# A change to a kernel

A Trainium2 kernel in Tile. Each change is traced through the code before it is run; then its result is given, and at the end why.

## The inputs

From the reference program:

~~~python
D_MODEL = 1024
BATCH = 1
SEQ = 512
DEPTH = 1
DEC_BATCH = 1
DEC_SEQ = 1024
PAST_LEN = 128
MIX_WIDTH = D_MODEL
ATT_WIDTH = MIX_WIDTH // 2
LRU_WIDTH = MIX_WIDTH - ATT_WIDTH
N_ATT_HEADS = 4
HEAD_DV = ATT_WIDTH // N_ATT_HEADS
HEAD_DK = HEAD_DV // 2
QK_WIDTH = N_ATT_HEADS * 2 * HEAD_DK
N_LRU_BLOCKS = 8
LRU_BLOCK = LRU_WIDTH // N_LRU_BLOCKS
CONV_W = 4
CONV_PAD_L = 2
RG_C = 8.0
D_FF = ((8 * D_MODEL // 3 + 255) // 256) * 256
IN_WIDTH = 2 * QK_WIDTH + ATT_WIDTH + 2 * LRU_WIDTH
Q_BLOCK = 128
NORM_EPS = 1e-6
kernel_name = "hymba_diffattn_rglru_encoder"
_drawn_inputs = setup_inputs
def setup_inputs(seed: int = 0) -> dict:
    key = jax.random.key(seed)
    ks = jax.random.split(key, 24)
    f32 = jnp.float32
    nrm = lambda k, shape, s: jax.random.normal(k, shape, f32) * s
    a8 = jax.random.uniform(ks[12], (DEPTH, 2, LRU_WIDTH), f32, 0.9, 0.999)
    a = a8 ** (1.0 / RG_C)
    lru_lambda = jnp.log(a) - jnp.log1p(-a)
    return {
        "x_prompt": nrm(ks[0], (BATCH, SEQ, D_MODEL), 1.0),
        "x_sample": nrm(ks[1], (DEC_BATCH, DEC_SEQ, D_MODEL), 1.0),
        "norm_mix": 1.0 + nrm(ks[2], (DEPTH, D_MODEL), 0.02),
        "w_in": nrm(ks[3], (DEPTH, D_MODEL, IN_WIDTH), D_MODEL ** -0.5),
        "conv_w": nrm(ks[4], (DEPTH, CONV_W, LRU_WIDTH), CONV_W ** -0.5),
        "conv_b": nrm(ks[5], (DEPTH, LRU_WIDTH), 0.02),
        "w_rg": nrm(ks[6], (DEPTH, 2, N_LRU_BLOCKS, LRU_BLOCK, LRU_BLOCK), LRU_BLOCK ** -0.5),
        "b_rg": nrm(ks[7], (DEPTH, 2, LRU_WIDTH), 0.02),
        "w_ig": nrm(ks[8], (DEPTH, 2, N_LRU_BLOCKS, LRU_BLOCK, LRU_BLOCK), LRU_BLOCK ** -0.5),
        "b_ig": nrm(ks[9], (DEPTH, 2, LRU_WIDTH), 0.02),
        "lru_lambda": lru_lambda,
        "lambda_q1": nrm(ks[10], (DEPTH, HEAD_DK), 0.1),
        "lambda_k1": nrm(ks[11], (DEPTH, HEAD_DK), 0.1),
        "lambda_q2": nrm(ks[13], (DEPTH, HEAD_DK), 0.1),
        "lambda_k2": nrm(ks[14], (DEPTH, HEAD_DK), 0.1),
        "subln_g": 1.0 + nrm(ks[15], (DEPTH, HEAD_DV), 0.02),
        "w_out": nrm(ks[16], (DEPTH, MIX_WIDTH, D_MODEL), MIX_WIDTH ** -0.5),
        "norm_ffn": 1.0 + nrm(ks[17], (DEPTH, D_MODEL), 0.02),
        "w_gate": nrm(ks[18], (DEPTH, D_MODEL, D_FF), D_MODEL ** -0.5),
        "w_up": nrm(ks[19], (DEPTH, D_MODEL, D_FF), D_MODEL ** -0.5),
        "w_down": nrm(ks[20], (DEPTH, D_FF, D_MODEL), D_FF ** -0.5),
        "norm_final": 1.0 + nrm(ks[21], (D_MODEL,), 0.02),
    }
def setup_inputs(seed=0):
    import zlib
    import numpy as np
    out = dict(_drawn_inputs(seed))
    spreads = {}
    factors = {'b_rg': 64.0,
     'b_ig': 45.076,
     'lambda_q1': 8.0,
     'lambda_k2': 2.803,
     'subln_g': 5.597,
     'norm_ffn': 4.578,
     'norm_final': 7.557}
    for name, (base, spread) in spreads.items():
        noise = np.random.default_rng([zlib.crc32(name.encode()), seed]).standard_normal(out[name].shape)
        drawn = base * np.exp(spread * noise) if base else spread * noise
        out[name] = __import__('jax').numpy.asarray(drawn.astype(out[name].dtype))
    for name, factor in factors.items():
        out[name] = (out[name] * factor).astype(out[name].dtype)
    return out
~~~

## The kernel

This version passes the check below.

~~~python
from contextlib import ExitStack
import numpy as np
import concourse.bass as bass
import concourse.bacc as bacc
import concourse.tile as tile
from concourse import mybir
from concourse.bass_utils import run_bass_kernel_spmd
F32 = mybir.dt.float32
F32R = mybir.dt.float32r
F16 = mybir.dt.float16
AF = mybir.ActivationFunctionType
ALU = mybir.AluOpType
PSUM = bass.MemoryType.PSUM
DRAM = bass.MemoryType.DRAM
P = 128
D = 1024
KC = D // P
SEQ_P = 512
SEQ_S = 1024
BLK = 512
NH = 4
DK = 64
NF = 2816 // P
EPS = 1e-6
LAM_INIT = 0.2
HALF = (P, BLK)
GELU_C = 0.7978845608028654
GELU_A = 0.044715
TABW = 1920
SLOPES = [2.0 ** (-8.0 * (h + 1) / NH) for h in range(NH)]
C_MIX, C_FFN, C_FIN, C_CW, C_CB, C_BR, C_BI, C_LAM, C_SUB = 0, 8, 16, 24, 40, 44, 52, 60, 68
NPAR = 69
N_RAW, AHEAD, CUT, G_P, G_S = 3, 2, 20, 1, 2
A1, A2, A3, A4, A5, A6, A7 = 120, 20, 0.6, 0.2, 200, 20, 250
def advance(main, total, *sides):
    done = 0.0
    debt = [0.0] * len(sides)
    for cost in main:
        done += cost
        for i, (gen, share, lo, hi) in enumerate(sides):
            while debt[i] < share * min(max((done / total - lo) / (hi - lo), 0.0), 1.0):
                try:
                    debt[i] += next(gen)
                except StopIteration:
                    debt[i] = float("inf")
def drain(gen):
    for _ in gen:
        pass
def build(tc, io, es):
    nc = tc.nc
    V, A, T = nc.vector, nc.scalar, nc.tensor
    def pool(stack, name, bufs=1, **kw):
        return stack.enter_context(tc.tile_pool(name=name, bufs=bufs, **kw))
    cp = pool(es, "const")
    smp = pool(es, "small", 2)
    dram = pool(es, "dram", 1, space=DRAM)
    rings = {}
    def ring(stack, name, bufs, side="left"):
        p = pool(stack, name, bufs, side=side)
        rings[name] = lambda shape, n, dt=F32: p.tile(list(shape), dt, name=n, tag=name)
    def small(n, name, bufs=2):
        return smp.tile([P, n], F32, name=name, tag=name, bufs=bufs)
    banks = {}
    def psum(stack, **bufs):
        for name, n in bufs.items():
            banks[name] = pool(stack, "ps_" + name, n, space=PSUM)
    def bank(name, tag):
        return banks[tag].tile([P, BLK], F32, name=name, tag=tag)
    def bank2(name, shape):
        return banks["sc"].tile(shape, F32, name=name, tag="sc")
    ring(es, "raw", N_RAW)
    ring(es, "main", 17)
    tabs = [dram.tile([P, TABW], F16, name=f"tab{h}") for h in range(NH)]
    par = cp.tile([P, NPAR], F32, name="par")
    nc.scalar.dma_start(par, io["par"])
    ident = cp.tile([P, P], F32, name="ident")
    nc.scalar.dma_start(ident, io["ident"])
    onesq = cp.tile([P, P], F32, name="onesq")
    V.memset(onesq, 1.0)
    ones = onesq[:, 0:1]
    neglam = cp.tile([P, 1], F32, name="neglam")
    subg = cp.tile([P, 1], F32, name="subg")
    hb = cp.tile([P, 16], F32, name="hb")
    n4sp = cp.tile([P, 8], F32, name="n4sp")
    p4sp = cp.tile([P, 8], F32, name="p4sp")
    def split(h, l, src):
        A.copy(h, src)
        V.tensor_tensor(l, src, h.bitcast(F32), ALU.subtract)
    def constants():
        for i in range(2):
            w = TABW // 2
            d32 = rings["att"]([P, w], "d32")
            nc.scalar.dma_start(d32, io["dist"][:, i * w:(i + 1) * w])
            for hd in range(NH):
                d16 = rings["att"]([P, w], "d16", F16)
                A.mul(d16, d32, -8.0 * SLOPES[hd])
                nc.sync.dma_start(tabs[hd][:, i * w:(i + 1) * w], d16)
        lv = rings["att"]([P, 4, DK], "lv")
        nc.scalar.dma_start(lv, io["lvec"])
        pr = rings["att"]([P, 2, DK], "pr")
        V.tensor_tensor(pr, lv[:, 0:4:2], lv[:, 1:4:2], ALU.mult)
        sm = small(2, "sm")
        V.tensor_reduce(sm, pr, mybir.AxisListType.X, ALU.add)
        ex = small(2, "ex")
        A.activation(ex, sm, AF.Exp)
        V.scalar_tensor_tensor(neglam, ex[:, 1:2], -LAM_INIT, ex[:, 0:1], ALU.add, ALU.subtract)
        V.tensor_scalar(subg, par[:, C_SUB:C_SUB + 1], 1.0 - LAM_INIT, None, ALU.mult)
        V.tensor_scalar(hb, par[:, C_BR:C_BR + 16], 0.5, None, ALU.mult)
        lam = par[:, C_LAM:C_LAM + 8]
        mx = small(8, "mx")
        ab = small(8, "ab")
        V.tensor_scalar(mx, lam, -1.0, 0.0, ALU.mult, ALU.max)
        V.scalar_tensor_tensor(ab, mx, 2.0, lam, ALU.mult, ALU.add)
        u = small(8, "u")
        A.activation(u, ab, AF.Exp, scale=-1.0)
        s = small(8, "s")
        V.tensor_scalar(s, u, 2.0, None, ALU.add)
        V.reciprocal(s, s)
        V.tensor_tensor(s, s, u, ALU.mult)
        s2 = small(8, "s2")
        V.tensor_tensor(s2, s, s, ALU.mult)
        acc = small(8, "acc")
        V.tensor_scalar(acc, s2, 1.0 / 15, 1.0 / 13, ALU.mult, ALU.add)
        for k in (11, 9, 7, 5, 3, 1):
            V.tensor_tensor(acc, acc, s2, ALU.mult)
            V.tensor_scalar(acc, acc, 1.0 / k, None, ALU.add)
        V.tensor_tensor(acc, acc, s, ALU.mult)
        V.scalar_tensor_tensor(acc, acc, 2.0, mx, ALU.mult, ALU.add)
        V.tensor_scalar(n4sp, acc, -4.0, None, ALU.mult)
        V.tensor_scalar(p4sp, acc, 4.0, None, ALU.mult)
    plan, ahead, on_pool, rings_of = [], [], set(), {}
    def fetch(n):
        while plan and len(ahead) < n:
            key = plan.pop(0)
            r = rings["raw"]([P, KC, P], "wr")
            nc.sync.dma_start(r, io[key[0]][key[1]].rearrange("p (k m) -> p k m", k=KC))
            wring = rings[rings_of.get(key[0], "w")]
            h = wring([P, 2, KC, P], "wh", F32R)
            h, l = h[:, 0], h[:, 1]
            A.copy(h, r)
            (nc.gpsimd if key in on_pool else V).tensor_tensor(l, r, h.bitcast(F32), ALU.subtract)
            ahead.append((key, (h, l)))
    def load_w(name, i):
        fetch(AHEAD + 1)
        key, w = ahead.pop(0)
        assert key == (name, i), (key, name, i)
        return w
    def ffn_plan(n, G):
        units, last = [], []
        for g0 in range(0, n, G):
            group = range(g0, min(g0 + G, n))
            units.append([(w, f) for f in group for w in ("w_gate", "w_up")] + last)
            last = [("w_down", f) for f in group]
        return units + [last]
    def mm3(out, wh, wl, ah, al, first, last):
        T.matmul(out, lhsT=wh, rhs=ah, start=first, stop=False)
        T.matmul(out, lhsT=wh, rhs=al, start=False, stop=False)
        T.matmul(out, lhsT=wl, rhs=ah, start=False, stop=last)
    class Block:
        def __init__(self, name, dt=F32, ring="main"):
            self.t = [rings[ring]([P, 2, BLK], f"{name}{i}", dt) for i in range(4)]
        def __getitem__(self, c):
            return self.t[c // 2][:, c % 2]
    def dense(out, w, act, order=tuple(range(KC))):
        for i, k in enumerate(order):
            mm3(out, w[0][:, k], w[1][:, k], act[0][k], act[1][k], i == 0, i == KC - 1)
    def rsqrt_cols(ve, n, who="m"):
        r = small(n, f"rs{who}{n}")
        t = small(n, f"rt{who}{n}")
        A.sqrt(t, ve)
        V.reciprocal(r, t)
        V.tensor_tensor(t, r, r, ALU.mult)
        V.tensor_tensor(t, t, ve, ALU.mult)
        V.tensor_scalar(t, t, -0.5, 1.5, ALU.mult, ALU.add)
        V.tensor_tensor(r, r, t, ALU.mult)
        return r
    def bcast_cols(tag, r, c0, who="m"):
        bc = bank("bc", tag)
        for i in range(4):
            dg = small(P, f"dg{who}", 1)
            V.tensor_scalar(dg, ident, r[:, c0 + i:c0 + i + 1], None, ALU.mult)
            T.matmul(bc[:, i * P:(i + 1) * P], lhsT=onesq, rhs=dg, start=True, stop=True)
        return bc
    def rms_rows(tag, x):
        acc = rings["mh"](HALF, "sqa")
        A.activation(acc, x[0], AF.Square)
        for c in range(1, KC):
            sq = rings["mh"](HALF, "sq")
            A.activation(sq, x[c], AF.Square)
            V.tensor_tensor(acc, acc, sq, ALU.add)
        return inv_rms(tag, acc)
    def inv_rms(tag, acc):
        ss = bank("ss", tag)
        for i in range(4):
            T.matmul(ss[:, i:i + 1], lhsT=acc[:, i * P:(i + 1) * P], rhs=ones, start=True, stop=True)
        ve = small(4, "ve")
        V.tensor_scalar(ve, ss[:, 0:4], 1.0 / D, EPS, ALU.mult, ALU.add)
        return bcast_cols(tag, rsqrt_cols(ve, 4), 0)
    length = {"p": SEQ_P, "s": SEQ_S}
    qkv = {s: [dram.tile([P, n], F32, name=f"qkv{s}{i}") for i in range(12)] for s, n in length.items()}
    cat = {s: [dram.tile([P, n], F32, name=f"cat{s}{i}") for i in range(8)] for s, n in length.items()}
    acts, rows = {}, {}
    def load_block(b, other=None, xring="raw"):
        h, l = acts[b] = Block(f"xh{b}", F32R), Block(f"xl{b}", F32R)
        acc = rings["mh"](HALF, "sqa")
        sqs = []
        for c in range(KC):
            if c % 2 == 0:
                r = rings[xring]([P, 2, BLK], "xc")
                nc.sync.dma_start(r, io["xt"][b][:, c * BLK:(c + 2) * BLK].rearrange("p (c t) -> p c t", c=2))
                if other is not None and c == 0:
                    other()
            g = par[:, C_MIX + c:C_MIX + c + 1]
            A.activation(h[c], r[:, c % 2], AF.Copy, scale=g)
            V.scalar_tensor_tensor(l[c], r[:, c % 2], g, h[c].bitcast(F32), ALU.mult, ALU.subtract)
            sq = rings["mh"](HALF, "sq") if c else acc
            A.activation(sq, r[:, c % 2], AF.Square)
            if c:
                V.tensor_tensor(acc, acc, sq, ALU.add)
            yield 2.0
        bc = inv_rms("mm", acc)
        rows[b] = rings["rows"](HALF, f"rms{b}")
        A.copy(rows[b], bc)
        yield 2.0
    def qkv_tiles(*heads):
        return [t for h in heads for t in (h, 4 + h, 8 + h)]
    def lru_tiles(*chunks):
        return [t for c in chunks for t in (12 + c, 16 + c)]
    IN_P = qkv_tiles(0, 1, 2, 3) + lru_tiles(0, 1, 2, 3)
    IN_S = (qkv_tiles(0) + lru_tiles(0) + qkv_tiles(1) + lru_tiles(1) + qkv_tiles(2) + lru_tiles(2, 3)
            + qkv_tiles(3))
    def proj(s, blocks, tiles, ready, state):
        n = len(blocks) * BLK
        for m in tiles:
            w = load_w("w_in", m)
            if m >= 16:
                gt = rings["lru"]([P, n], "gt")
            elif m >= 12:
                state["xr"] = xr = rings["xr"]([P, SEQ_S + 3], f"xr{s}")
                V.memset(xr[:, 0:2], 0.0)
                V.memset(xr[:, n + 2:n + 3], 0.0)
            for b, blk in enumerate(blocks):
                pm = bank("pm", "mm")
                dense(pm, w, acts[blk])
                if m >= 16:
                    V.tensor_tensor(gt[:, b * BLK:(b + 1) * BLK], pm, rows[blk], ALU.mult)
                elif m >= 12:
                    V.tensor_tensor(xr[:, b * BLK + 2:(b + 1) * BLK + 2], pm, rows[blk], ALU.mult)
                else:
                    ev = rings["mh"](HALF, "ev")
                    V.tensor_tensor(ev, pm, rows[blk], ALU.mult)
                    nc.scalar.dma_start(qkv[s][m][:, b * BLK:(b + 1) * BLK], ev)
                yield 5.1
            done[s].add(m)
            if m >= 16:
                ready.append((m - 16, state["xr"], gt))
    def lru(s, ready):
        n = length[s]
        nb = n // BLK
        z = n / SEQ_S
        for _ in range(4):
            while not ready:
                yield 0.5
            c, xr, gt = ready.pop(0)
            gr = rings["lh"]((P, 4, P), "gr")
            nc.sync.dma_start(gr, io["w_gates"][c].rearrange("p (k m) -> p k m", k=4))
            gh = rings["lh"]((P, 4, P), "gh", F32R)
            gl = rings["lh"]((P, 4, P), "gl", F32R)
            split(gh, gl, gr)
            xc = rings["lru"]([P, n], "xcv")
            def col(o):
                return par[:, o:o + 1]
            A.activation(xc, xr[:, 0:n], AF.Identity, scale=col(C_CW + 4 * c), bias=col(C_CB + c))
            for j in range(1, 4):
                V.scalar_tensor_tensor(xc, xr[:, j:j + n], col(C_CW + 4 * c + j), xc, ALU.mult, ALU.add)
                yield 1.5 * z
            xh = rings["lru"]([P, n], "xch", F32R)
            xl = rings["lru"]([P, n], "xcl", F32R)
            split(xh, xl, xc)
            yield 1.2 * z
            hs = []
            for d in range(2):
                k = 4 * d + c
                av = rings["lru"]([P, n], "a")
                bv = rings["lru"]([P, n], "bt")
                mv = rings["lru"]([P, n], "mu")
                for b in range(nb):
                    w = slice(b * BLK, (b + 1) * BLK)
                    pr = bank("pr", "lru")
                    mm3(pr, gh[:, 2 * d], gl[:, 2 * d], xh[:, w], xl[:, w], True, True)
                    tr = rings["lh"](HALF, "tr")
                    A.activation(tr, pr, AF.Tanh, scale=0.5, bias=hb[:, k:k + 1])
                    pi = bank("pi", "lru")
                    mm3(pi, gh[:, 2 * d + 1], gl[:, 2 * d + 1], xh[:, w], xl[:, w], True, True)
                    A.activation(bv[:, w], pi, AF.Tanh, scale=0.5, bias=hb[:, 8 + k:9 + k])
                    A.activation(av[:, w], tr, AF.Exp, scale=n4sp[:, k:k + 1], bias=n4sp[:, k:k + 1])
                    A.activation(tr, tr, AF.Tanh, scale=p4sp[:, k:k + 1], bias=p4sp[:, k:k + 1])
                    A.activation(mv[:, w], av[:, w], AF.Square)
                    V.scalar_tensor_tensor(mv[:, w], mv[:, w], 1.0, tr, ALU.add, ALU.mult)
                    V.scalar_tensor_tensor(bv[:, w], bv[:, w], 1.0, xc[:, w], ALU.add, ALU.mult)
                    yield 2.0
                V.tensor_scalar(mv, mv, 1e-12, None, ALU.max)
                A.activation(mv, mv, AF.Sqrt, scale=0.25)
                V.tensor_tensor(bv, bv, mv, ALU.mult)
                if d == 0:
                    V.tensor_tensor_scan(bv, av, bv, 0.0, ALU.mult, ALU.add)
                else:
                    V.tensor_tensor_scan(bv[:, ::-1], av[:, ::-1], bv[:, ::-1], 0.0, ALU.mult, ALU.add)
                hs.append(bv)
                yield 3.8 * z
            V.tensor_tensor(hs[0], hs[0], hs[1], ALU.add)
            ge = rings["lru"]([P, n], "ge")
            A.activation(ge, gt, AF.Square)
            V.scalar_tensor_tensor(ge, ge, 1.0 / GELU_A, gt, ALU.add, ALU.mult)
            A.activation(ge, ge, AF.Tanh, scale=GELU_C * GELU_A)
            V.scalar_tensor_tensor(ge, ge, 1.0, gt, ALU.add, ALU.mult)
            yield 3.0 * z
            V.scalar_tensor_tensor(ge, hs[0], 0.5, ge, ALU.mult, ALU.mult)
            nc.scalar.dma_start(cat[s][4 + c], ge)
            yield 2.7 * z
    def two(n, name, dt=F32, ring="att"):
        if n == BLK:
            t = rings[ring]([P, 2, n], name, dt)
            return [t[:, 0], t[:, 1]]
        return [rings[ring]([P, n], f"{name}{m}", dt) for m in range(2)]
    def attention(s, done):
        n = length[s]
        nk = n // P
        z = n / SEQ_S
        for hd in range(NH):
            while 8 + hd not in done[s]:
                yield 1.3
            tab = rings["att"]([P, TABW], "tab", F16)
            nc.sync.dma_start(tab, tabs[hd])
            def both(i, n=n, w=slice(None)):
                r = two(n, "ld", ring="main")
                for m in range(2):
                    src = qkv[s][i][m * DK:(m + 1) * DK, w]
                    nc.sync.dma_start(r[m][0:DK], src)
                    nc.sync.dma_start(r[m][DK:P], src)
                return r
            r = both(4 + hd)
            K = two(n, "kt", F32R)
            for m in range(2):
                A.copy(K[m], r[m])
                V.tensor_tensor(K[m][DK:P], r[m][DK:P], K[m][DK:P].bitcast(F32), ALU.subtract)
                yield 1.2 * z
            vr = rings["main"]([P, n], "vr")
            nc.sync.dma_start(vr, qkv[s][8 + hd])
            vh, vl = two(n, "v", F32R)
            for g in range(n // BLK):
                w = slice(g * BLK, (g + 1) * BLK)
                pt = bank("pt", "aux")
                for i in range(4):
                    T.transpose(pt[:, i * P:(i + 1) * P], vr[:, g * BLK + i * P:g * BLK + (i + 1) * P], ident)
                split(vh[:, w], vl[:, w], pt)
                yield 0.6
            ot = rings["main"]([P, n], "ot")
            z0 = small(nk, f"z0{nk}")
            ve = small(nk, f"ov{nk}")
            for g in range(n // 256):
                if g % 2 == 0:
                    r = both(hd, BLK, slice(g * 256, g * 256 + BLK))
                    qh, ql = two(BLK, "qh", F32R), two(BLK, "ql", F32R)
                    for m in range(2):
                        split(qh[m], ql[m], r[m])
                        yield 0.6
                wh = [rings["att"]([P, 4, 256], f"wth{i}", F32R) for i in range(nk // 4)]
                wl = [rings["att"]([P, 4, 256], f"wtl{i}", F32R) for i in range(nk // 4)]
                for j in range(2):
                    q0 = g * 256 + j * P
                    qs = slice(q0 % BLK, q0 % BLK + P)
                    qi = q0 // P
                    pp, zs = two(n, "pb"), []
                    if n == BLK:
                        sc2 = bank2("sc2", [P, 2, n])
                    for m in range(2):
                        sc = sc2[:, m] if n == BLK else bank2("sc", [P, n])
                        for b in range(n // BLK):
                            w = slice(b * BLK, (b + 1) * BLK)
                            T.matmul(sc[:, w], lhsT=qh[m][:, qs], rhs=K[m][:, w], start=True, stop=False)
                            T.matmul(sc[:, w], lhsT=ql[m][:, qs], rhs=K[m][:, w], start=False, stop=True)
                        mn = small(1, "mn", 4)
                        V.tensor_tensor_reduce(out=pp[m], in0=sc, in1=tab[:, 896 - q0:896 - q0 + n], scale=-0.125,
                                               scalar=3e38, op0=ALU.add, op1=ALU.min, accum_out=mn)
                        zz = z0[:, qi:qi + 1] if m == 0 else small(1, "z1", 4)
                        A.activation(pp[m], pp[m], AF.Exp, scale=-1.0, bias=mn, accum_out=zz)
                        zs.append(zz)
                        yield 1.5 * z
                    cf = small(1, "cf", 4)
                    V.reciprocal(cf, zs[1])
                    V.scalar_tensor_tensor(cf, zs[0], neglam, cf, ALU.mult, ALU.mult)
                    V.scalar_tensor_tensor(pp[0], pp[1], cf, pp[0], ALU.mult, ALU.add)
                    yield 1.5 * z
                    for i in range(nk // 4):
                        pt = bank("ptw", "aux")
                        for kk in range(4):
                            k0 = (4 * i + kk) * P
                            T.transpose(pt[:, kk * P:(kk + 1) * P], pp[0][:, k0:k0 + P], ident)
                        jq = slice(j * P, (j + 1) * P)
                        split(wh[i][:, :, jq], wl[i][:, :, jq], pt.rearrange("p (k q) -> p k q", k=4))
                        yield 0.7
                pv = bank("pv", "pv")
                for kc in range(nk):
                    w = slice(kc * P, (kc + 1) * P)
                    mm3(pv[:, 0:256], vh[:, w], vl[:, w], wh[kc // 4][:, kc % 4], wl[kc // 4][:, kc % 4],
                        kc == 0, kc == nk - 1)
                gq = slice(g * 256, (g + 1) * 256)
                A.copy(ot[:, gq], pv[:, 0:256])
                sq = rings["osq"]([P, 256], "osq")
                A.activation(sq, ot[:, gq], AF.Square)
                for j in range(2):
                    T.matmul(pv[:, 256 + j:257 + j], lhsT=sq[:, j * P:(j + 1) * P], rhs=ones, start=True, stop=True)
                vg = ve[:, 2 * g:2 * g + 2]
                zg = z0[:, 2 * g:2 * g + 2]
                V.scalar_tensor_tensor(vg, zg, EPS, zg, ALU.mult, ALU.mult)
                V.scalar_tensor_tensor(vg, pv[:, 256:258], 1.0 / P, vg, ALU.mult, ALU.add)
                yield 2.0
            r = rsqrt_cols(ve, nk, "a")
            for g in range(n // BLK):
                w = slice(g * BLK, (g + 1) * BLK)
                bc = bcast_cols("pv", r, 4 * g, "a")
                V.scalar_tensor_tensor(ot[:, w], ot[:, w], subg, bc, ALU.mult, ALU.mult)
                nc.scalar.dma_start(cat[s][hd][:, w], ot[:, w])
                yield 1.5
    LAST = (4, 5, 6, 7, 0, 1, 2, 3)
    def out_load(s, b, g, xring="main", iring="main"):
        x = Block(f"x{s}{b}", ring=xring)
        for i in range(4):
            nc.scalar.dma_start(x.t[i], io["xt"][g][:, 2 * i * BLK:2 * (i + 1) * BLK].rearrange("p (c t) -> p c t", c=2))
        act = Block("ih", F32R, iring), Block("il", F32R, iring)
        for c in LAST:
            r = rings["mh"](HALF, "ir")
            nc.sync.dma_start(r, cat[s][c][:, b * BLK:(b + 1) * BLK])
            split(act[0][c], act[1][c], r)
        return x, act
    def out_proj(x, act):
        for m in range(KC):
            w = load_w("w_out", m)
            pm = bank("po", "mm")
            dense(pm, w, act, LAST)
            V.tensor_tensor(x[m], x[m], pm, ALU.add)
            yield 5.1
    def norm_split(x, tag):
        bc = rms_rows(tag, x)
        h, l = Block("h2h", F32R), Block("h2l", F32R)
        for c in range(KC):
            y = rings["mh"](HALF, "ny")
            V.scalar_tensor_tensor(y, x[c], par[:, C_FFN + c:C_FFN + c + 1], bc, ALU.mult, ALU.mult)
            split(h[c], l[c], y)
        return h, l
    def ffn(X, H, G, down_tags, hring):
        def down(group, hd):
            i = 0
            dw = {f: load_w("w_down", f) for f in group}
            for b, x in enumerate(X):
                for m in range(KC):
                    pd = bank("pd", down_tags[i % len(down_tags)])
                    i += 1
                    for f in group:
                        mm3(pd, dw[f][0][:, m], dw[f][1][:, m], *hd[f, b], f == group[0], f == group[-1])
                    V.tensor_tensor(x[m], x[m], pd, ALU.add)
                    yield 0.64 * len(group)
        def unit(group, hd, last):
            for f in group:
                gw = load_w("w_gate", f)
                uw = load_w("w_up", f)
                for b, act in enumerate(H):
                    pg = bank("pg", "mm")
                    dense(pg, gw, act)
                    yield 5.1
                    pu = bank("pu", "mm")
                    dense(pu, uw, act)
                    t = rings[hring](HALF, "t")
                    A.activation(t, pg, AF.Tanh, scale=0.5)
                    V.scalar_tensor_tensor(t, t, 1.0, pg, ALU.add, ALU.mult)
                    V.tensor_tensor(t, t, pu, ALU.mult)
                    hh = rings["mh"](HALF, "hh", F32R)
                    hl = rings[hring](HALF, "hl", F32R)
                    A.mul(hh, t, 0.5)
                    V.scalar_tensor_tensor(hl, t, 0.5, hh.bitcast(F32), ALU.mult, ALU.subtract)
                    hd[f, b] = (hh, hl)
                    yield 5.1
            if last is not None:
                yield from last
        last = None
        for g0 in range(0, NF, G):
            group = range(g0, min(g0 + G, NF))
            hd = {}
            yield unit(group, hd, last)
            last = down(group, hd)
        yield last
    def final_norm(x, tag, g):
        bc = rms_rows(tag, x)
        for c in range(KC):
            V.scalar_tensor_tensor(x[c], x[c], par[:, C_FIN + c:C_FIN + c + 1], bc, ALU.mult, ALU.mult)
            eng = nc.sync if c % 2 else nc.scalar
            eng.dma_start(io["out"][g][:, c * BLK:(c + 1) * BLK], x[c])
    ready = {"p": [], "s": []}
    def chain(*gens):
        for g in gens:
            yield from g
    done = {"p": set(), "s": set()}
    scan = chain(lru("p", ready["p"]), lru("s", ready["s"]))
    att_p, att_s = attention("p", done), attention("s", done)
    def w_in(tiles):
        return [("w_in", m) for m in tiles]
    w_out = [("w_out", m) for m in range(KC)]
    up = ffn_plan(NF, G_P)
    plan += w_in(IN_P + IN_S)
    rest = w_out + sum(up[:CUT], []) + w_out + sum(up[CUT:], []) + w_out + sum(ffn_plan(NF, G_S), [])
    left = es.enter_context(ExitStack())
    right = es.enter_context(ExitStack())
    ps = es.enter_context(ExitStack())
    psum(ps, mm=3, sc=1, pv=1, aux=1, lru=1)
    ring(left, "w", 3)
    ring(left, "mh", 4)
    ring(left, "rows", 2)
    ring(right, "lru", 8, "right")
    ring(right, "lh", 5, "right")
    ring(right, "xr", 1, "right")
    top = right.enter_context(ExitStack())
    ring(top, "att", 10, "right")
    ring(top, "osq", 1, "right")
    drain(load_block(0, lambda: fetch(1), "main"))
    fetch(AHEAD)
    on_pool |= set(plan)
    constants()
    state = {}
    advance(proj("p", [0], IN_P, ready["p"], state), 102.0, (att_p, A1, 0.0, 1.0), (scan, A2, 0.6, 1.0),
            (load_block(1), 20.0, A3, 1.0))
    advance(chain(load_block(2), proj("s", [1, 2], IN_S, ready["s"], state)), 225.0,
            (att_p, 300.0, 0.0, A4), (scan, A5, 0.0, 1.0))
    drain(att_p)
    drain(scan)
    top.close()
    right.close()
    left.close()
    ps.close()
    psum(ps, mm=3, sc=1, pv=1, aux=2)
    ring(left, "w", 4)
    ring(left, "mh", 8)
    plan += rest
    on_pool |= set(rest[:-3 * NF])
    fetch(AHEAD)
    ring(right, "att", 17, "right")
    ring(right, "osq", 2, "right")
    xp, ip = out_load("p", 0, 0)
    advance(out_proj(xp, ip), 41.0, (att_s, A6, 0.0, 1.0))
    hp = norm_split(xp, "mm")
    ffn_p = ffn([xp], [hp], G_P, ["mm"], "mh")
    advance((c for _ in range(CUT) for c in next(ffn_p)), 15.4 * G_P * CUT, (att_s, A7, 0.0, 1.0))
    drain(att_s)
    right.close()
    ring(right, "xs", 8, "right")
    top = right.enter_context(ExitStack())
    ring(top, "is", 8, "right")
    X, H = [], []
    for b in range(2):
        if b == 1:
            for u in ffn_p:
                drain(u)
            final_norm(xp, "mm", 0)
        x, act = out_load("s", b, b + 1, "xs", "is")
        X.append(x)
        drain(out_proj(x, act))
        H.append(norm_split(x, "mm"))
    top.close()
    ring(right, "wd", 3, "right")
    ring(right, "hs", 9, "right")
    on_pool.clear()
    rings_of["w_down"] = "wd"
    for u in ffn(X, H, G_S, ["aux", "pv", "aux"], "hs"):
        drain(u)
    for b, x in enumerate(X):
        final_norm(x, "mm", b + 1)
_SHAPES = [("xt", (3, P, KC * BLK)), ("par", (P, NPAR)), ("ident", (P, P)),
           ("dist", (P, TABW)), ("lvec", (P, 4, DK)), ("w_in", (20, P, KC * P)),
           ("w_gates", (4, P, 4 * P)), ("w_out", (8, P, KC * P)), ("w_gate", (NF, P, KC * P)),
           ("w_up", (NF, P, KC * P)), ("w_down", (NF, P, D))]
def kernel(**inputs):
    i = {k: np.asarray(v) for k, v in inputs.items()}
    c = np.ascontiguousarray
    def fmajor(x):
        return x.reshape(-1, BLK, KC, P).transpose(0, 3, 2, 1).reshape(-1, P, KC * BLK)
    def wtiles(w, n):
        return c(w.reshape(KC, P, n, P).transpose(2, 1, 0, 3).reshape(n, P, KC * P))
    def cols(v):
        return v.reshape(-1, P).T
    x_all = np.concatenate([i["x_prompt"][0], i["x_sample"][0]], 0)
    wg = np.zeros((4, P, 4, P), i["w_rg"].dtype)
    for d in range(2):
        for t, w in enumerate((i["w_rg"][0, d], i["w_ig"][0, d])):
            for n in range(8):
                r = (n % 2) * 64
                wg[n // 2, r:r + 64, 2 * d + t, r:r + 64] = w[n]
    par = np.concatenate([
        cols(i["norm_mix"][0]), cols(i["norm_ffn"][0]), cols(i["norm_final"]),
        i["conv_w"][0].reshape(4, 4, P).transpose(2, 1, 0).reshape(P, 16),
        cols(i["conv_b"][0]), cols(i["b_rg"][0]), cols(i["b_ig"][0]), cols(i["lru_lambda"][0]),
        cols(i["subln_g"][0])], 1)
    lvec = np.stack([i[f"lambda_{n}"][0] for n in ("q1", "k1", "q2", "k2")], 0)
    pos = np.arange(P)[:, None] + 896 - np.arange(TABW)[None, :]
    arrays = {
        "xt": c(fmajor(x_all)), "par": c(par),
        "ident": np.eye(P, dtype=np.float32), "dist": np.abs(pos).astype(np.float32),
        "lvec": c(np.broadcast_to(lvec[None], (P, 4, DK))),
        "w_in": wtiles(i["w_in"][0], 20), "w_gates": c(wg.reshape(4, P, 4 * P)),
        "w_out": wtiles(i["w_out"][0], KC), "w_gate": wtiles(i["w_gate"][0], NF),
        "w_up": wtiles(i["w_up"][0], NF), "w_down": c(i["w_down"][0].reshape(NF, P, D)),
    }
    nc = bacc.Bacc("TRN2", target_bir_lowering=False, num_devices=1)
    io = {n: nc.dram_tensor(n, s, F32, kind="ExternalInput").ap() for n, s in _SHAPES}
    io["out"] = nc.dram_tensor("out", (3, P, KC * BLK), F32, kind="ExternalOutput").ap()
    with tile.TileContext(nc) as tc, ExitStack() as es:
        build(tc, io, es)
    r = run_bass_kernel_spmd(nc, [arrays], core_ids=[0])
    y = np.asarray(r.results[0]["out"]).reshape(3, P, KC, BLK).transpose(0, 3, 2, 1).reshape(-1, D)
    return c(y[:SEQ_P])[None], c(y[SEQ_P:])[None]
~~~

## The check

Each version is built for the chip and then run in the instruction-level simulator with its race detector on. The run must end, and the outputs must be finite and agree with the reference within bounds. A version can fail by a data race, a semaphore race, a deadlock, NaN or inf, wrong values, a read of memory that it has not written, or a refusal by the build. The simulator fills memory that was never written with NaN and refuses most reads of bytes that still belong to an earlier tile. Tile gives a tile its slot at its first write; tiles of one tag take their slots in the order in which the code first writes them, while other ready work may be reordered; a deadlock over slots is found when the kernel is built.

## Change 1, to the kernel above

~~~diff
--- before.py
+++ after.py
@@ -31,7 +31,7 @@
 C_MIX, C_FFN, C_FIN, C_CW, C_CB, C_BR, C_BI, C_LAM, C_SUB = 0, 8, 16, 24, 40, 44, 52, 60, 68
 NPAR = 69
 N_RAW, AHEAD, CUT, G_P, G_S = 3, 2, 20, 1, 2
-A1, A2, A3, A4, A5, A6, A7 = 120, 20, 0.6, 0.2, 200, 20, 250
+A1, A2, A3, A4, A5, A6, A7, B1 = 120, 20, 0.8, 60, 140, 6, 250, 16
 def advance(main, total, *sides):
     done = 0.0
     debt = [0.0] * len(sides)
@@ -43,6 +43,9 @@
                     debt[i] += next(gen)
                 except StopIteration:
                     debt[i] = float("inf")
+def take(gen, n):
+    for _ in range(n):
+        yield next(gen)
 def drain(gen):
     for _ in gen:
         pass
@@ -207,7 +210,8 @@
         for c in range(KC):
             if c % 2 == 0:
                 r = rings[xring]([P, 2, BLK], "xc")
-                nc.sync.dma_start(r, io["xt"][b][:, c * BLK:(c + 2) * BLK].rearrange("p (c t) -> p c t", c=2))
+                with tc.high_priority(50 if other else 0):
+                    nc.sync.dma_start(r, io["xt"][b][:, c * BLK:(c + 2) * BLK].rearrange("p (c t) -> p c t", c=2))
                 if other is not None and c == 0:
                     other()
             g = par[:, C_MIX + c:C_MIX + c + 1]
@@ -218,7 +222,7 @@
             if c:
                 V.tensor_tensor(acc, acc, sq, ALU.add)
             yield 2.0
-        bc = inv_rms("mm", acc)
+        bc = inv_rms("lru", acc)
         rows[b] = rings["rows"](HALF, f"rms{b}")
         A.copy(rows[b], bc)
         yield 2.0
@@ -229,31 +233,36 @@
     IN_P = qkv_tiles(0, 1, 2, 3) + lru_tiles(0, 1, 2, 3)
     IN_S = (qkv_tiles(0) + lru_tiles(0) + qkv_tiles(1) + lru_tiles(1) + qkv_tiles(2) + lru_tiles(2, 3)
             + qkv_tiles(3))
-    def proj(s, blocks, tiles, ready, state):
+    def proj(s, blocks, tiles, ready):
         n = len(blocks) * BLK
-        for m in tiles:
-            w = load_w("w_in", m)
-            if m >= 16:
-                gt = rings["lru"]([P, n], "gt")
-            elif m >= 12:
-                state["xr"] = xr = rings["xr"]([P, SEQ_S + 3], f"xr{s}")
-                V.memset(xr[:, 0:2], 0.0)
-                V.memset(xr[:, n + 2:n + 3], 0.0)
+        xr = None
+        for t0 in [0] + list(range(2, len(tiles))):
+            group = tiles[t0:t0 + (1 if t0 else 2)]
+            w, dst = {}, {}
+            for m in group:
+                w[m] = load_w("w_in", m)
+                if m >= 16:
+                    dst[m] = gt = rings["lru"]([P, n], "gt")
+                elif m >= 12:
+                    xr = rings["xr"]([P, SEQ_S + 3], f"xr{s}")
+                    V.memset(xr[:, 0:2], 0.0)
+                    V.memset(xr[:, n + 2:n + 3], 0.0)
+                    dst[m] = xr[:, 2:n + 2]
             for b, blk in enumerate(blocks):
-                pm = bank("pm", "mm")
-                dense(pm, w, acts[blk])
-                if m >= 16:
-                    V.tensor_tensor(gt[:, b * BLK:(b + 1) * BLK], pm, rows[blk], ALU.mult)
-                elif m >= 12:
-                    V.tensor_tensor(xr[:, b * BLK + 2:(b + 1) * BLK + 2], pm, rows[blk], ALU.mult)
-                else:
-                    ev = rings["mh"](HALF, "ev")
-                    V.tensor_tensor(ev, pm, rows[blk], ALU.mult)
-                    nc.scalar.dma_start(qkv[s][m][:, b * BLK:(b + 1) * BLK], ev)
-                yield 5.1
-            done[s].add(m)
-            if m >= 16:
-                ready.append((m - 16, state["xr"], gt))
+                for m in group:
+                    pm = bank("pm", "mm")
+                    dense(pm, w[m], acts[blk])
+                    o = slice(b * BLK, (b + 1) * BLK)
+                    if m in dst:
+                        V.tensor_tensor(dst[m][:, o], pm, rows[blk], ALU.mult)
+                    else:
+                        ev = rings["mh"](HALF, "ev")
+                        V.tensor_tensor(ev, pm, rows[blk], ALU.mult)
+                        nc.scalar.dma_start(qkv[s][m][:, o], ev)
+                    yield 5.1
+            done[s].update(group)
+            if group[-1] >= 16:
+                ready.append((group[-1] - 16, xr, gt))
     def lru(s, ready):
         n = length[s]
         nb = n // BLK
@@ -424,16 +433,18 @@
                 nc.scalar.dma_start(cat[s][hd][:, w], ot[:, w])
                 yield 1.5
     LAST = (4, 5, 6, 7, 0, 1, 2, 3)
-    def out_load(s, b, g, xring="main", iring="main"):
+    def res_load(s, b, g, xring="main"):
         x = Block(f"x{s}{b}", ring=xring)
         for i in range(4):
             nc.scalar.dma_start(x.t[i], io["xt"][g][:, 2 * i * BLK:2 * (i + 1) * BLK].rearrange("p (c t) -> p c t", c=2))
+        return x
+    def out_load(s, b, iring):
         act = Block("ih", F32R, iring), Block("il", F32R, iring)
         for c in LAST:
             r = rings["mh"](HALF, "ir")
             nc.sync.dma_start(r, cat[s][c][:, b * BLK:(b + 1) * BLK])
             split(act[0][c], act[1][c], r)
-        return x, act
+        return act
     def out_proj(x, act):
         for m in range(KC):
             w = load_w("w_out", m)
@@ -450,7 +461,8 @@
             split(h[c], l[c], y)
         return h, l
     def ffn(X, H, G, down_tags, hring):
-        def down(group, hd):
+        hd = {}
+        def down(group):
             i = 0
             dw = {f: load_w("w_down", f) for f in group}
             for b, x in enumerate(X):
@@ -461,34 +473,40 @@
                         mm3(pd, dw[f][0][:, m], dw[f][1][:, m], *hd[f, b], f == group[0], f == group[-1])
                     V.tensor_tensor(x[m], x[m], pd, ALU.add)
                     yield 0.64 * len(group)
-        def unit(group, hd, last):
+        def hidden(f, b, gw, uw):
+            pg = bank("pg", "mm")
+            dense(pg, gw, H[b])
+            yield 5.1
+            pu = bank("pu", "mm")
+            dense(pu, uw, H[b])
+            t = rings[hring](HALF, "t")
+            A.activation(t, pg, AF.Tanh, scale=0.5)
+            V.scalar_tensor_tensor(t, t, 1.0, pg, ALU.add, ALU.mult)
+            V.tensor_tensor(t, t, pu, ALU.mult)
+            hh = rings["mh"](HALF, "hh", F32R)
+            hl = rings[hring](HALF, "hl", F32R)
+            A.mul(hh, t, 0.5)
+            V.scalar_tensor_tensor(hl, t, 0.5, hh.bitcast(F32), ALU.mult, ALU.subtract)
+            hd[f, b] = (hh, hl)
+            yield 5.1
+        def unit(group, last):
+            if last is None:
+                w = {f: (load_w("w_gate", f), load_w("w_up", f)) for f in group}
+                for b in range(len(H)):
+                    for f in group:
+                        yield from hidden(f, b, *w[f])
+                return
             for f in group:
                 gw = load_w("w_gate", f)
                 uw = load_w("w_up", f)
-                for b, act in enumerate(H):
-                    pg = bank("pg", "mm")
-                    dense(pg, gw, act)
-                    yield 5.1
-                    pu = bank("pu", "mm")
-                    dense(pu, uw, act)
-                    t = rings[hring](HALF, "t")
-                    A.activation(t, pg, AF.Tanh, scale=0.5)
-                    V.scalar_tensor_tensor(t, t, 1.0, pg, ALU.add, ALU.mult)
-                    V.tensor_tensor(t, t, pu, ALU.mult)
-                    hh = rings["mh"](HALF, "hh", F32R)
-                    hl = rings[hring](HALF, "hl", F32R)
-                    A.mul(hh, t, 0.5)
-                    V.scalar_tensor_tensor(hl, t, 0.5, hh.bitcast(F32), ALU.mult, ALU.subtract)
-                    hd[f, b] = (hh, hl)
-                    yield 5.1
-            if last is not None:
-                yield from last
+                for b in range(len(H)):
+                    yield from hidden(f, b, gw, uw)
+            yield from last
         last = None
         for g0 in range(0, NF, G):
             group = range(g0, min(g0 + G, NF))
-            hd = {}
-            yield unit(group, hd, last)
-            last = down(group, hd)
+            yield unit(group, last)
+            last = down(group)
         yield last
     def final_norm(x, tag, g):
         bc = rms_rows(tag, x)
@@ -507,8 +525,8 @@
         return [("w_in", m) for m in tiles]
     w_out = [("w_out", m) for m in range(KC)]
     up = ffn_plan(NF, G_P)
-    plan += w_in(IN_P + IN_S)
-    rest = w_out + sum(up[:CUT], []) + w_out + sum(up[CUT:], []) + w_out + sum(ffn_plan(NF, G_S), [])
+    plan += w_in(IN_P + IN_S) + w_out
+    rest = sum(up[:CUT], []) + w_out + sum(up[CUT:], []) + w_out + sum(ffn_plan(NF, G_S), [])
     left = es.enter_context(ExitStack())
     right = es.enter_context(ExitStack())
     ps = es.enter_context(ExitStack())
@@ -523,21 +541,33 @@
     ring(top, "att", 10, "right")
     ring(top, "osq", 1, "right")
     drain(load_block(0, lambda: fetch(1), "main"))
-    fetch(AHEAD)
     on_pool |= set(plan)
+    p = proj("p", [0], IN_P, ready["p"])
+    for _ in range(2):
+        next(p)
     constants()
-    state = {}
-    advance(proj("p", [0], IN_P, ready["p"], state), 102.0, (att_p, A1, 0.0, 1.0), (scan, A2, 0.6, 1.0),
-            (load_block(1), 20.0, A3, 1.0))
-    advance(chain(load_block(2), proj("s", [1, 2], IN_S, ready["s"], state)), 225.0,
-            (att_p, 300.0, 0.0, A4), (scan, A5, 0.0, 1.0))
+    advance(p, 92.0, (att_p, A1, 0.0, 1.0), (scan, A2, 0.6, 1.0), (load_block(1), 20.0, A3, 1.0))
+    lb = load_block(2)
+    for _ in range(KC):
+        next(lb)
+    p = proj("s", [1, 2], IN_S, ready["s"])
+    for _ in range(2):
+        next(p)
+    drain(lb)
+    advance(take(p, B1), 5.1 * B1, (att_p, 300.0, 0.0, 1.0), (scan, A4, 0.0, 1.0))
     drain(att_p)
+    top.close()
+    ring(top, "ip", 8, "right")
+    ip = out_load("p", 0, "ip")
+    advance(p, 5.1 * (38 - B1), (scan, A5, 0.0, 1.0))
     drain(scan)
+    xp = res_load("p", 0, 0)
+    drain(out_proj(xp, ip))
     top.close()
     right.close()
-    left.close()
     ps.close()
     psum(ps, mm=3, sc=1, pv=1, aux=2)
+    left.close()
     ring(left, "w", 4)
     ring(left, "mh", 8)
     plan += rest
@@ -545,8 +575,8 @@
     fetch(AHEAD)
     ring(right, "att", 17, "right")
     ring(right, "osq", 2, "right")
-    xp, ip = out_load("p", 0, 0)
-    advance(out_proj(xp, ip), 41.0, (att_s, A6, 0.0, 1.0))
+    for _ in range(A6):
+        next(att_s)
     hp = norm_split(xp, "mm")
     ffn_p = ffn([xp], [hp], G_P, ["mm"], "mh")
     advance((c for _ in range(CUT) for c in next(ffn_p)), 15.4 * G_P * CUT, (att_s, A7, 0.0, 1.0))
@@ -557,14 +587,15 @@
     ring(top, "is", 8, "right")
     X, H = [], []
     for b in range(2):
+        act = out_load("s", b, "is")
+        x = res_load("s", b, b + 1, "xs")
         if b == 1:
             for u in ffn_p:
                 drain(u)
-            final_norm(xp, "mm", 0)
-        x, act = out_load("s", b, b + 1, "xs", "is")
+            final_norm(xp, "aux", 0)
         X.append(x)
         drain(out_proj(x, act))
-        H.append(norm_split(x, "mm"))
+        H.append(norm_split(x, "pv"))
     top.close()
     ring(right, "wd", 3, "right")
     ring(right, "hs", 9, "right")
~~~

### Trace

**Step 1. Hunks in order.**
- a. Pacing constants change; `B1 = 16`; `take` is added.
- b. `load_block`: the x DMAs get `tc.high_priority`; `inv_rms` moves from PSUM tag "mm" (3 slots) to "lru" (1 slot).
- c. `proj`: the first group holds two tiles with the block loop outside; `state` becomes a local `xr`; rings "w", "xr", "lru", "mh".
- d. `out_load` is split into `res_load` and `out_load`.
- e. `ffn`: one `hd`; the first unit loads the weights of the whole group; rings "w", "mh", `hring`.
- f. `plan`: the first `w_out` moves into the early plan.
- g. Driver: hand-stepped `proj` and `load_block(2)`; new ring "ip" (8); the prompt's `out_load`, `res_load` and `out_proj` move before the pool closes.
- h. Tail: `out_load` and `res_load` come before the rest of `ffn_p`; norm tags become "aux" and "pv".

**Step 2. Tag "lru" in `inv_rms`.** `ss` takes the single slot and is read by `V.tensor_scalar(ve, ss[:, 0:4], ...)`. `bc` is then written, after that read. `A.copy(rows[b], bc)` is emitted before the next yield, so no `pr` or `pi` lies between in code order. One slot suffices.

**Step 3. Is `rows[2]` set before `proj` reads it?** `load_block` yields 8 times in its loop. The `KC` calls of `next(lb)` therefore stop before `inv_rms`, with `acts[2]` fully written. The two `next(p)` emit b=0 for tiles 0 and 4, which read `rows[1]`. `drain(lb)` sets `rows[2]`, and the next item is b=1. `load_block(1)` costs 18 against a share of 20, and 18 items of 5.1 give 91.8/92 = 0.998. The debt target is 20 × (0.198/0.2) = 19.8, above 18, so that generator finishes. Ring "rows" has 2 slots: `rows[2]` reuses the slot of `rows[0]`, whose readers are all in the prompt's `proj`.

**Step 4. Weight ring in the first phase (3 slots).** `load_w` fetches up to 3 entries and pops one. For the prompt's first group, k0 is already ahead, and weights k1, k2, then k3 are emitted before any of its matmuls. `A.copy` of k3 waits for k0's slot. That slot is freed by `dense` on k0, which needs only `acts[0]` from earlier instructions. For the sample, s0 and s1 are already ahead, and s2 and s3 are emitted. s3 needs the slot of s0, which is read by b=0 and by b=1 after `drain(lb)`. The b=1 matmul takes the third "mm" slot or the one freed by the last prompt tile. It needs `acts[2]`, emitted earlier, and not s3. The `rows[2]` copy carries another tag, so it may be ordered before the s3 copy. The raw ring holds s2 and s3 only after the x loads of block 2 were emitted. No cycle forms.

**Step 5. Ring "main" (17) at block 2.** `acts[0]` and `acts[1]` hold 16 slots. `acts[2]` needs the slots of `acts[0]`, released by the prompt's last matmuls, which precede it in code. `att_p` is exhausted in the first `advance`: its 81.2 of work and 7.8 of idle yields stay below the share of 120. Its tiles precede `acts[2]` in write order, with 16 then held by blocks 1 and 2. Each head of `att_p` needs `ld`, `vr`, `ot` and a further `ld` tile. `ot` is first written at the end of g=0, after the g=0 `ld` is consumed. For n=512, g runs over 0 and 1 and only g=0 loads, so one rotating slot carries ld, vr, ld, ot in turn.

**Step 6. `out_load("p", 0, "ip")`: who has written `cat["p"]`?** Tiles 0 to 3 come from `att_p`, drained just before. Tiles 4 to 7 come from `lru("p")`, which advances only through `scan`. They are read first, since `LAST` begins with 4. The cost of one prompt chunk at z=0.5 is:
- conv 3 × 0.75 = 2.25
- split 0.6
- two directions × (2.0 + 1.9) = 7.8
- 1.5 + 1.35 = 2.85

This totals 13.5 per chunk and 54 for four. The store of chunk 3 is emitted once 52.65 has been yielded.

**Step 7. First `advance`.** The items are `IN_P` indices 2 to 19, and item j has done = 5.1j. The scan target is 20 × (done/92 − 0.6)/0.4: j=11 gives 0.49, j=12 gives 3.26, j=13 gives 6.03. Index 13 (tile 16) is item 12. Its `ready.append` follows the yield, so it runs when item 13 is requested. Idle yields of 0.5 bring the debt to 3.5 after j=12. The final target is 19.9, so at least 16.4 of real work is done: chunk 0 and about 3 of chunk 1. Chunk 1 is ready from item 15, where the target is 11.6, well before chunk 0 ends at debt 17. All four chunks have been appended to `ready["p"]` when the generator is exhausted.

**Step 8. Second `advance`.** It has a fresh debt with share `A4 = 60` over 16 items. The remaining prompt work is about 37.6, so `lru("p")` finishes near item 11. All four `cat["p"][4 + c]` stores precede the reads in code, and the DRAM tiles come from a tracked pool. The suspicion closes.

**Step 9. Rings "xr" (1) and "lru" (8).** All four prompt `xr` and `gt` tiles are emitted while the scan has only reached chunk 1. In code order "lru" holds gt1, gt2, gt3, and xc, xh, xl of chunk 1, then a, bt, mu. gt2 waits on no `xr`: its input is `pm`. `xr` 2 needs only the conv of chunk 1, which needs `xc` 1. `xc` 1 is emitted at debt 17, at item 17 (target 17.1), after gt2 (item 16) and before gt3 (item 18). Then gt1 to gt3, xc, xh, xl, a and bt make 8, and mu a ninth.

**Step 10. Following that count.**
- xh and xl are emitted at debt 19.25 to 19.85, at item 18, after gt3's write.
- The direction block is emitted at debt 19.85, below 19.9. It first writes bv, av, mv.
- Live at that point: gt1 (read by `ge` of chunk 1, later), gt2, gt3, xc (read in both directions), xh, xl (read in d=1), bv and av, which is eight.
- `A.activation(mv[:, w], av[:, w], AF.Square)` needs a ninth slot.
- gt1 is released only after d=1. xc, xh and xl are released after d=1's tiles, which follow mv in write order. av and bv are released after the scan, which needs mv.

**Step 11. Against the passing code.** There the target is 20 × (5.1i/102 − 0.6)/0.4: i=13 gives 2.5, i=14 gives 5.0, i=15 gives 7.5, i=20 gives 20. Idle debt reaches 5.0, chunk 0 ends at 18.5, and chunk 1 starts at i=20, after gt3. It then also has gt1 to gt3 ahead of xc, xh, xl, bv, av, mv, which is nine by step 10's count on a ring of 8. That version builds, so the count overstates something.

The `xr` ring resolves part of it: gt2 and gt3 are late at run time. Write order within the tag still puts them first, so this count does not reconcile fully with the printed lines. The new order holds the same set of tiles as the old one, and in chunk 0 it holds at d=1 xc, xh, xl, hs[0], three new tiles, gt0 and gt1. The changed lines add no tile to that peak. The count therefore cannot separate the two versions and is not a finding against the change.

**Step 12. Late pools.** "ip" takes 8 × 4 KiB, against "att" at 10 × 4 KiB, so it fits. The first sample unit holds 4 weights on a ring of 4, and the two fetched ahead wait for matmuls that need only H. In the tail at b=1, `act` fills "is" after the b=0 `out_proj`. Its `ir` tiles precede `ffn_p`'s on "mh" and are released by the splits. "xs" holds 4 + 4. The weight key order matches `plan` and `rest`.

**Step 13. Forecast.** The riskiest new read is `cat["p"][7]`, covered by the share `A4 = 60` against 37.6 of remaining work. A slot deadlock on "lru", "main" or "w" is the leading residual risk, because step 11 stays unreconciled and the sample pacing changed. A pass is forecast, narrowly.

Verdict before the run: it passes the check (chance of passing: 55 in 100).

### Result

The version deadlocked.

~~~text
DeadlockException: Deadlock detected!
Tile xrp_1827 (needed by I-1828, InstMemset from kernel.py::248) is waiting for a slot of tag 'xr' of pool 'xr' (bufs=1); all of that tag's slots are held by xrp_1694.
Tile mu_1924 (needed by I-1938, InstActivation from kernel.py::307) is waiting for a slot of tag 'lru' of pool 'lru' (bufs=8); all of that tag's slots are held by a_1922, bt_1923, gt_1616, gt_1766, gt_1889, xch_1918, xcl_1919, xcv_1864.
Tile xp01_3883 (needed by I-3887, InstDMACopy from kernel.py::439) is waiting for a slot of tag 'main' of pool 'main' (bufs=17); all of that tag's slots are held by xh10_1742, xh11_1743, xh12_1744, xh13_1745, xh20_1971, xh21_1972, xh22_1973, xh23_1974, xl10_1746, xl11_1747, xl12_1748, xl13_1749, xl20_1975, xl21_1976, xl22_1977, xl23_1978, xp00_3882.
Tile pr_2157 (needed by I-2158, InstMatmult from kernel.py::159) is waiting for a slot of tag 'lru' of pool 'ps_lru' (bufs=1); all of that tag's slots are held by bc_2107.
Tile rms2_2120 (needed by I-2121, InstTensorCopy from kernel.py::227) is waiting for a slot of tag 'rows' of pool 'rows' (bufs=2); all of that tag's slots are held by rms0_251, rms1_1969.
Tile pm_2218 (needed by I-2219, InstMatmult from kernel.py::159) is waiting for a slot of tag 'mm' of pool 'ps_mm' (bufs=3); all of that tag's slots are held by pm_1830, pm_2122, pm_2173.
Tile wh_2314 (needed by I-2315, InstTensorCopy from kernel.py::143) is waiting for a slot of tag 'w' of pool 'w' (bufs=3); all of that tag's slots are held by wh_2028, wh_2033, wh_2215.
Tile wr_2601 (needed by I-2602, InstDMACopy from kernel.py::139) is waiting for a slot of tag 'raw' of pool 'raw' (bufs=3); all of that tag's slots are held by wr_2312, wr_2412, wr_2518.
If the tiles on a line above must be live at the same time, raise bufs= for their tag or give some of them another tag.
  line 646, in kernel: with tile.TileContext(nc) as tc, ExitStack() as es:
~~~

## Trying a fix

Waiting mu_1924 finds eight "lru" slots full. In the passing order the next direction's pr and pi matmuls could run before that write and release xch_1918 and xcl_1919. Here pr_2157 waits for the single ps_lru slot held by bc_2107, block 2's broadcast, put there by `inv_rms("lru", acc)`. Its copy into rms2_2120 waits for rms0_251, still needed to evacuate pm_1830 into xrp_1827. That waits for xrp_1694, freed by chunk 2's conv, whose xcv follows mu_1924 in tag order. The cycle closes. The other lines follow from it. The repair must keep the row broadcast out of the bank the scan needs. "mm" serves: the scan never takes it. A ninth SBUF "lru" slot would cost 4 KiB beside nearly full pools.

~~~diff
--- before.py
+++ after.py
@@ -223,5 +223,5 @@
                 V.tensor_tensor(acc, acc, sq, ALU.add)
             yield 2.0
-        bc = inv_rms("lru", acc)
+        bc = inv_rms("mm", acc)
         rows[b] = rings["rows"](HALF, f"rms{b}")
         A.copy(rows[b], bc)
~~~

With bc on "mm", the next pr and pi can run, xh and xl are released, and mu gets a slot; chunk 2 then frees xr and rows. Meanwhile pm_1830, bc and one sample pm may fill the three "mm" slots, but no scan instruction needs them. Chunk 2 with gt2 and gt3 counts eight. The remaining risk is a second slot fault in the moved prompt out_proj or the tail, which the early deadlock may have hidden. Chance of passing: 80 in 100.

The patched version passed the check.

The run confirms that taking `inv_rms` off tag "lru" removes the deadlock; it was not run on a chip. The patch cures the fault for the check. It gives up the change's move of the block norms off "mm". The try's "must keep the row broadcast out of the bank" is too strong: a third "rows" slot would also let the copy drain `bc`. It was not run, and it costs 2 KiB where the printed pools leave only about 1 KiB of the roughly 208 KiB that the Trainium skill's page on SBUF gives as usable, so room would have to be made first.

## Why change 1 failed

The deciding rule comes from the check: a tile takes its slot at its first write, and tiles of one tag are first written in code order. It leaves the matmuls of d=1 free to run before the `mu` write of d=0, since they write PSUM, and the activation that frees the bank between `pr` and `pi` writes `tr` on ring "lh", not ring "lru". That early release protected the same overfull count in the passing kernel, where `bc` sat on "mm".

On a chip. The build stops while the instructions are being ordered, so no program exists and nothing reaches a chip.

The trace in hindsight. Step 10 named exactly the eight holders in the message. Step 11 discarded them: "The count therefore cannot separate the two versions."

The mismatch came from a false line in step 10: "xc, xh and xl are released after d=1's tiles". That holds for `xc` only. The last readers of `xh` and `xl` are d=1's `mm3` calls, which need no new tile of the SBUF ring. Step 11's "gt2 and gt3 are late at run time" is also false: neither waits on ring "xr".

Step 2 closed with "One slot suffices", which is false here: it assumes that `A.copy(rows[b], bc)` completes once emitted. Step 4's "No cycle forms" rests on the same gap, since the `rows[2]` copy needs the slot of `rows[0]`. Step 3 noted that the readers of `rows[0]` "are all in the prompt's `proj`" without checking that the last `xr` write waits on chunk 2's conv through the one-slot ring. Joining steps 2, 3 and 10 gives the cycle.

Step 7's "about 3 of chunk 1" is 4.85, so step 8's remainder is 35.65 (54 − 18.35), not 37.6, and `lru("p")` finishes at item 10, not 11, which changes nothing. The patched version keeps those pacing constants and passes.

To carry over. When a PSUM tile moves onto a one-slot tag shared with an interleaved generator, follow its release through the slot that its reader's output needs, back to where that generator is suspended. When a slot count also overflows in the passing code, find the early release that saves it there and test whether the change blocks it.
